# A change to a kernel

A Trainium2 kernel in raw Bass. Each change is traced through the code before it is run; then its result is given, and at the end why.

## The inputs

From the reference program:

~~~python
D_MODEL = 1024
BATCH = 1
SEQ = 256
DEPTH = 1
HEAD_DIM = 64
RMS_EPS = 1e-6
NEG_INF = -1e30
ATTN_SCALE = HEAD_DIM ** -0.5
POOL_WIDTH = 512
POOL_GROUPS = 4
POOL_GROUP_DIM = POOL_WIDTH // POOL_GROUPS
POOL_WINDOWS = (2, 4, 8, 16)
SWA_Q_HEADS = 8
SWA_KV_HEADS = 2
SWA_GROUP = SWA_Q_HEADS // SWA_KV_HEADS
SWA_WINDOW = 128
SWA_BLOCK = 128
SWA_WIDTH = SWA_Q_HEADS * HEAD_DIM
SWA_KV_WIDTH = SWA_KV_HEADS * HEAD_DIM
MOBA_HEADS = 8
MOBA_BLOCK = 256
MOBA_TOPK = 3
MOBA_Q_CHUNK = 64
MOBA_WIDTH = MOBA_HEADS * HEAD_DIM
N_BRANCH = 3
IN_SIZES = (POOL_WIDTH, POOL_WIDTH,
            SWA_WIDTH, SWA_KV_WIDTH, SWA_KV_WIDTH, SWA_WIDTH,
            MOBA_WIDTH, MOBA_WIDTH, MOBA_WIDTH, MOBA_WIDTH,
            N_BRANCH * D_MODEL)
IN_WIDTH = sum(IN_SIZES)
DEPTH_2 = 2
CHUNK = 64
LEFT_CHUNKS = 8
BAND_CHUNKS = LEFT_CHUNKS + 1
BAND = BAND_CHUNKS * CHUNK
MIX_WIDTH = D_MODEL
RWKV_WIDTH = MIX_WIDTH // 2
ATT_WIDTH = MIX_WIDTH - RWKV_WIDTH
DECAY_LORA = 64
def setup_inputs(seed=0):
    out = dict(first_inputs(seed))
    for name, value in second_inputs(seed + 1).items():
        if name != "x":
            out[name + "_2"] = value
    return out
def setup_inputs(seed=0):
    import zlib
    import numpy as np
    out = dict(_drawn_inputs(seed))
    spreads = {}
    factors = {'sink_logits': 8.0,
     'l0_a0_2': 3.565,
     'l0_k_k_2': 4.249,
     'l0_lnx_b_2': 6.618,
     'l1_pw1_b_2': 6.966,
     'l1_dw_b_2': 3.564,
     'l1_ln_b_2': 7.48,
     'l1_pw2_b_2': 4.721}
    for name, (base, spread) in spreads.items():
        noise = np.random.default_rng([zlib.crc32(name.encode()), seed]).standard_normal(out[name].shape)
        drawn = base * np.exp(spread * noise) if base else spread * noise
        out[name] = __import__('jax').numpy.asarray(drawn.astype(out[name].dtype))
    for name, factor in factors.items():
        out[name] = (out[name] * factor).astype(out[name].dtype)
    return out
~~~

## The kernel

This version passes the check below. Parts that the changes do not touch are left out, as marked.

~~~python
from contextlib import ExitStack
import math
import numpy as np
import concourse.bass as bass
from concourse import mybir
F32 = mybir.dt.float32
F32R = mybir.dt.float32r
ALU = mybir.AluOpType
ACT = mybir.ActivationFunctionType
AX_X = mybir.AxisListType.X
P = 128
T = 256
NT = T // P
DM = 1024
# ... lines 15 to 76 left out
class Plan:
# ... lines 78 to 80 left out
    def use(self, name, bank=None):
        if bank is None:
            bank = self.turn
            self.turn ^= 1
        assert name not in self.uses
        self.uses[name] = (bank, self.count[bank])
        self.count[bank] += 1
        return name
    def unit(self, kind, w, row, col, last):
        self.units.append((kind, w, row, col))
        self.done[len(self.units) - 1] = last
def plan():
# ... lines 93 to 101 left out
        for b, bank in enumerate(banks):
# ... lines 103 to 124 left out
    s.unit("T", "w_in", 0, BZ + 256, s.use("bz1"))
    t_units("cq", "w_in", CQ, 2)
    t_units("ck", "w_in", CK, 2)
    nat_units("cv", "w_in", CV, (6, 7))
    t_units("cz", "w_in", CZ, 2)
# ... lines 130 to 137 stand in the diff
    t_units("q2_", "l0_w_in_2", Q2, 2)
    t_units("k2_", "l0_w_in_2", K2, 2)
    nat_units("v2_", "l0_w_in_2", V2, (6, 7))
    for i in RW_ORDER:
        s.unit("T", "l0_w_in_2", 0, 256 * i, s.use(f"rw{i}"))
    heads(16, 8)
    for name in ("z", "a", "gg"):
        s.use(f"{name}0", 6), s.use(f"{name}1", 7)
    s.use("kn", 6), s.use("kn_b0", 7), s.use("kn_b1", 6)
# ... lines 147 to 153 stand in the diff
                s.use(f"{name}_{g}", rot % 8)
                rot += 1
# ... lines 156 to 182 left out
    for i in range(4):
        s.unit("T", "l1_pw1_2", 0, 256 * i, s.use(f"pa{i}"))
        s.unit("T", "l1_pw1_2", 0, DM + 256 * i, s.use(f"pb{i}"))
        s.use(f"taps{i}", 4 + i)
    s.use("lnm"), s.use("lnv")
    proj_out("pw", "l1_pw2_2")
    ffn("f1", "l1_ffn_up_2", "l1_ffn_down_2")
# ... lines 190 to 196 stand in the diff
GAIN = {"n0": "norm_g", "n2": "l0_norm_mix_2", "f0": "l0_norm_ffn_2", "n4": "l1_norm_mix_2",
        "f1": "l1_norm_ffn_2"}
def build(nc, A, consts_d, ext_d, out_d):
# ... lines 200 to 211 left out
    with ctx:
# ... lines 213 to 215 left out
        def E(name):
            if name not in sems:
                sems[name] = ctx.enter_context(nc.semaphore(name))
            return sems[name]
# ... lines 220 to 226 left out
        xn = sb("xn", [P, NT, DM])
# ... lines 228 to 230 left out
        small = sb("small", [P, 128])
# ... lines 232 to 249 left out
        def slot(n, count=1):
            return arena[:, n * 1024:(n + count) * 1024]
        def oslot(n, count=1):
            return over[:, n * 1024:(n + count) * 1024]
        def chunks(ap):
            return ap.rearrange("p (c t) -> p c t", t=T)
        def tiles(ap):
            return ap.rearrange("p (s n) -> p s n", s=NT)
        def vcol(name, i=0):
            return vt[:, VROW[name] + i:VROW[name] + i + 1]
        MS = small[:, 0:2]
        SS = small[:, 116:120]
        RSTD, MHALF, NMAX = small[:, 2:4], small[:, 4:6], small[:, 8:24]
        DEN, ES = small[:, 24:40], small[:, 40:56]
# ... lines 264 to 280 left out
        gate = chunks(slot(11, 2))
        merged = chunks(slot(0, 2))
# ... lines 283 to 288 stand in the diff
        rT, kT, vT = chunks(slot(0)), chunks(slot(1)), chunks(slot(2))
        xwa, xg = arena[:, 3072:3072 + T], arena[:, 3072 + T:3072 + 2 * T]
        q2, k2, v2 = chunks(slot(7)), chunks(slot(8)), tiles(slot(12))
        keep = slot(9)
# ... lines 293 to 295 left out
        LD, aT, gT = (ap.rearrange("p c t -> p (c t)") for ap in (ytmp[:, :, :], extra_t[:, :, :], chunks(slot(6))))
        kk, rk, Lc, Pprev = spare(1, 8), spare(0, 8), spare(1, 0), spare(0, 0)
        Pc, Pinv, bonus = slot(9), LD, oslot(3)
        aTil, bTil, kTil, rTil = oslot(2), slot(5), slot(1), slot(0)
# ... lines 300 to 306 left out
        def products(g):
            return slot((7, 9, 8, 12)[g])
# ... lines 309 to 313 left out
        acc = chunks(slot(0, 2))
        upad = arena[:, 2048:2048 + 8 * (PAD + T)].rearrange("p (c t) -> p c t", t=PAD + T)
        lnsq = chunks(slot(5, 2))
        lnmean, lnsd = slot(7)[:, 0:T], slot(7)[:, T:2 * T]
# ... lines 318 to 324 left out
        def bank(name):
            return banks[:, PL.uses[name][0], :]
        def wait_full(eng, name):
            b, n = PL.uses[name]
            eng.wait_ge(filled[b], n + 1)
        def wait_empty(eng, name):
            b, n = PL.uses[name]
            eng.wait_ge(emptied[b], n + 1)
        def full(name):
            return filled[PL.uses[name][0]]
        def empty(name):
            return emptied[PL.uses[name][0]]
# ... lines 337 to 358 left out
        def combo_cols(g):
            tt, par = divmod(g, 2)
            return [(tt, par + 2 * i) for i in range(4)]
# ... lines 362 to 368 left out
        def _(sp):
            for s in range(NT):
                sp.dma_start(xn[:, s, :], A["x"][0, s * P:(s + 1) * P, :]).then_inc(E("x_loaded"), 16)
# ... lines 372 to 383 left out
            sp.dma_start(out_d[0].rearrange("(s p) n -> p s n", p=P), xn[:, :, :]).then_inc(E("out_stored"), 16)
            sp.wait_ge(E("out_stored"), 16)
        @block.gpsimd
        def _(pool):
            nc.gpsimd.memset(MHALF, -0.5).then_inc(E("pool_consts"), 1)
            nc.gpsimd.memset(EPSG, 64e-5).then_inc(E("pool_consts"), 1)
# ... lines 390 to 401 stand in the diff
            rstd(2)
# ... lines 403 to 420 left out
            pool.dma_start(gfin, bass.AP(tensor=A["final_norm_g"].tensor, offset=0, ap=[[0, P], [1, DM]]))\
                .then_inc(E("gain_loaded"), 16)
# ... lines 423 to 429 left out
            for i in range(2):
                for j in range(2):
# ... lines 432 to 445 stand in the diff
            pool.dma_start(lora[64:128, 1, :], A["l0_a2_2"]).then_inc(E("lora_loaded"), 16)
# ... lines 447 to 450 left out
            wait_empty(pool, "bo1")
            for c in range(4):
                nc.gpsimd.tensor_scalar(chunks(bonus)[:, c, :], chunks(bonus)[:, c, :], vcol("l0_lnx_b_2", c), None,
                                        ALU.add).then_inc(E("bonus_shifted"), 1)
# ... lines 455 to 475 left out
            pool.dma_start(gfin, bass.AP(tensor=A["final_norm_2"].tensor, offset=0, ap=[[0, P], [1, DM]]))\
                .then_inc(E("gain_loaded"), 16)
            rstd(2)
        @block.scalar
        def _(act):
            chain = [0]
            unit = [0]
            ysplit = [0]
            def mark(ins):
                chain[0] += 1
                ins.then_inc(E("act_steps"), 1)
            def sync():
                act.wait_ge(E("act_steps"), chain[0])
            def split(u):
# ... lines 490 to 494 left out
                nc.scalar.activation(wh[:, u % WBUFS, :], raw[:, u % RAWS, :], ACT.Copy).then_inc(E("hi_split"), 1)
            def next_unit():
                split(unit[0] + 2)
                unit[0] += 1
            def copy_out(dst, name, cols=512, scale=1.0):
                wait_full(act, name)
                src = bank(name)[:, 0:cols]
# ... lines 502 to 508 stand in the diff
                for t, c in order:
                    if residual:
                        wait_empty(act, f"{residual}_{2 * t + c}" if residual.startswith("dn") else f"{residual}{c}_{t}")
# ... lines 512 to 517 stand in the diff
                    for i in range(2):
                        k = 2 * q + i
                        nc.scalar.activation(xh[:, k, :], bank(f"{tag}_t{q}")[:, i * T:(i + 1) * T], ACT.Copy,
                                             scale=vcol(GAIN[tag], k)).then_inc(E("norm_hi"), 1)
            def silu_tanh(name, k):
# ... lines 523 to 525 left out
                nc.scalar.activation(thb[:, k % 2, 0:512], bank(name), ACT.Tanh, scale=0.5).then_inc(E("silu_tanh"), 1)
# ... lines 527 to 532 left out
            def exps(a):
# ... lines 534 to 536 left out
                for i, (lo, hi) in enumerate(((0, P), (P, 384))):
                    nc.scalar.activation(att[:, a % 2, lo:hi], att[:, a % 2, lo:hi], ACT.Exp, bias=m[:, i:i + 1],
                                         accum_out=DEN[:, 2 * k + i:2 * k + i + 1]).then_inc(E("exp_done"), 1)
# ... lines 540 to 542 left out
            def heads_step(s, base, n, with_unit=True):
                if 1 <= s <= n:
# ... lines 545 to 548 left out
                    nc.scalar.activation(ptb[:, a % 2, :], bank(f"pt{a}")[:, 0:384], ACT.Copy).then_inc(emptied[4], 1)
# ... lines 550 to 610 left out
            def step():
                s = next(heads, None)
                if s is None:
                    next_unit()
                else:
                    heads_step(s, 0, 16)
# ... lines 617 to 635 left out
            for m in range(3):
                for i in range(4):
# ... lines 638 to 641 left out
                    else:
                        wait_empty(act, f"pr{m - 1}_{i}")
                    nc.scalar.activation(gate[:, 2 * i:2 * i + 2, :], chunks(bank(name)), ACT.Tanh, scale=0.5)\
                        .then_inc(empty(name), 1)
                    step()
                for i in range(2):
                    step()
            for k in range(8):
                act.wait_ge(E("merged"), k // 2 + 1)
                nc.scalar.activation(xh[:, k, :], merged[:, k, :], ACT.Copy, scale=0.5).then_inc(E("merged_hi"), 1)
            if STOP < 2:
# ... lines 653 to 661 stand in the diff
            for i in range(2):
                next_unit()
# ... lines 664 to 673 left out
            for n, u in enumerate(RW_ORDER):
# ... lines 675 to 678 left out
                for j in range(2):
                    nc.scalar.activation(thb[:, n % 2, 257 * j + 1:257 * j + 257], bank(name)[:, j * T:(j + 1) * T],
                                         ACT.Copy, scale=vcol("l0_shift_mu_2", 2 * u + j)).then_inc(E("mu_part"), 1)
                heads_step(n, 16, 8, with_unit=n < 6)
                if n == 0:
                    wait_empty(act, "rw6")
                    nc.scalar.activation(xwa[0:64, :], xwa[0:64, :], ACT.Tanh).then_inc(E("xw_tanh"), 1)
                    nc.scalar.activation(xg, xg, ACT.Tanh, scale=0.5).then_inc(E("xg_tanh"), 1)
# ... lines 687 to 794 left out
            def taps_out(i):
# ... lines 796 to 798 left out
                for j in range(2):
                    ins = nc.scalar.activation(ytmp[:, 1, j * T:(j + 1) * T], bank(f"taps{i}")[:, j * T:(j + 1) * T],
                                               ACT.Identity, scale=0.5, bias=vcol("l1_dw_b_2", 2 * i + j))
                    if j:
                        ins.then_inc(empty(f"taps{i}"), 1)
# ... lines 804 to 806 left out
            for i in range(4):
# ... lines 808 to 810 left out
                for tag, dst, fn, scale, bias in (("pa", ytmp, ACT.Identity, 1.0, lambda c: vcol("l1_pw1_b_2", c)),
# ... lines 812 to 815 left out
                    for j in range(2):
                        ins = nc.scalar.activation(dst[:, 0, j * T:(j + 1) * T], bank(f"{tag}{i}")[:, j * T:(j + 1) * T],
                                                   fn, scale=scale, bias=bias(2 * i + j))
                        if j:
                            ins.then_inc(empty(f"{tag}{i}"), 1)
                        else:
                            mark(ins)
# ... lines 823 to 825 left out
                    tap_diagonals(i + 1)
# ... lines 827 to 849 stand in the diff
                return
            ffn("f1", FF_STEPS, "pw")
            squares("dnf1")
        @block.vector
        def _(dve):
            chain = [0]
            unit = [0]
            ysplit = [0]
            def mark(ins):
                chain[0] += 1
                ins.then_inc(E("dve_steps"), 1)
                return chain[0]
            def sync(n=None):
                dve.wait_ge(E("dve_steps"), n or chain[0])
            def split(u):
# ... lines 865 to 869 left out
                nc.vector.tensor_tensor(wl[:, u % WBUFS, :], raw[:, u % RAWS, :], wh[:, u % WBUFS, :].bitcast(F32),
                                        ALU.subtract).then_inc(E("lo_split"), 1)
# ... lines 872 to 874 left out
            norms = [0]
            xsplits = [0]
            def scale_rows(natural_gain=False):
                for s in range(NT):
                    dve.wait_ge(E("rstd_ready"), norms[0] + s + 1)
                    if natural_gain:
                        nc.vector.scalar_tensor_tensor(out=xn[:, s, :], in0=xn[:, s, :], scalar=RSTD[:, s:s + 1],
                                                       in1=gfin, op0=ALU.mult, op1=ALU.mult)\
                            .then_inc(E("out_ready" if natural_gain == 2 else "normed_natural"), 1)
                    else:
                        nc.vector.tensor_scalar(scratch[:, s * DM:(s + 1) * DM], xn[:, s, :], RSTD[:, s:s + 1], None,
                                                ALU.mult).then_inc(E("rows_scaled"), 1)
                norms[0] += NT
# ... lines 888 to 911 left out
            def scores(a):
# ... lines 913 to 917 left out
                src = bank(f"sc{a}")
# ... lines 919 to 997 left out
            def step():
                if head[0] < 18:
                    heads_step(head[0], 0, 16)
# ... lines 1001 to 1016 left out
            for m in range(3):
# ... lines 1018 to 1020 left out
                for i in range(2):
                    step()
                    for j in range(2):
# ... lines 1024 to 1028 left out
                        nc.vector.scalar_tensor_tensor(out=dst, in0=gate[:, 2 * q:2 * q + 2, :], scalar=1.0,
                                                       in1=chunks(bank(name)), op0=ALU.add, op1=ALU.mult)\
                            .then_inc(empty(name), 1)
                        if m:
# ... lines 1033 to 1037 left out
                            nc.vector.tensor_tensor(merged[:, 2 * q:2 * q + 2, :], merged[:, 2 * q:2 * q + 2, :], dst,
                                                    ALU.add).then_inc(E("merged" if m == 2 else "gated"), 1)
                    after()
            for k in range(8):
                dve.wait_ge(E("merged_hi"), k + 1)
                nc.vector.scalar_tensor_tensor(out=xl[:, k, :], in0=merged[:, k, :], scalar=0.5,
                                               in1=xh[:, k, :].bitcast(F32), op0=ALU.mult, op1=ALU.subtract)\
# ... lines 1045 to 1051 stand in the diff
                            next_unit()
                    for s in range(NT):
                        name = f"{tag}{c}_{s}"
# ... lines 1055 to 1065 stand in the diff
                next_unit()
            dve.wait_ge(E("band_ready"), 1)
            next_unit()
            for n, u in enumerate(RW_ORDER):
                dve.wait_ge(E("mu_part"), 2 * n + 2)
                name = f"rw{u}"
                for j in range(2):
# ... lines 1073 to 1077 left out
                    if j:
                        ins.then_inc(empty(name), 1)
# ... lines 1080 to 1085 left out
                if n == 0:
                    dve.wait_ge(E("xg_tanh"), 1)
                    nc.vector.tensor_scalar(xg, xg, 1.0, 0.5, ALU.add, ALU.mult).then_inc(E("xg_ready"), 1)
                elif n == 2:
# ... lines 1090 to 1097 left out
                    nc.vector.tensor_tensor_scan(Lc, keep, LD, 0.0, ALU.mult, ALU.add).then_inc(E("cumulated"), 1)
                elif n == 3:
                    dve.wait_ge(E("cumulated"), 1)
                    nc.vector.tensor_tensor(Pprev, Lc, LD, ALU.subtract).then_inc(E("prev_log"), 1)
                    wait_empty(dve, "kn")
                    mark(nc.vector.tensor_scalar(rk[:, 0:T], rk[:, 0:T], 1e-12, None, ALU.max))
                    sync()
                    nc.vector.reciprocal(rk[:, 0:T], rk[:, 0:T]).then_inc(E("key_norms"), 1)
                elif n == 5:
                    for i in range(2):
                        h = slice(512 * i, 512 * i + 512)
# ... lines 1109 to 1139 stand in the diff
            sync()
            wait_full(dve, "sc23")
# ... lines 1142 to 1146 left out
            nc.vector.tensor_tensor(by_chunk(kHat), by_chunk(kTil), pcb, ALU.mult).then_inc(E("scaled_keys"), 1)
            nc.vector.tensor_tensor(bTil, aT, Pinv, ALU.mult).then_inc(E("scaled_keys"), 1)
            dve.wait_ge(E("scaled_keys"), 3)
            nc.vector.tensor_tensor(by_chunk(bHat), by_chunk(bTil), pcb, ALU.mult).then_inc(E("scaled_keys"), 1)
            nc.vector.tensor_tensor(rTil, rTil, Pc, ALU.mult).then_inc(E("scaled_keys"), 1)
            for i in range(2):
                wait_full(dve, f"bo{i}")
                nc.vector.tensor_tensor(bonus[:, 512 * i:512 * i + 512], bank(f"bo{i}"), slot(2)[:, 512 * i:512 * i + 512],
# ... lines 1155 to 1161 stand in the diff
                m = const(mask).rearrange("p (o t) -> p o t", o=1).broadcast_to([P, 4, P])
                ins = nc.vector.tensor_tensor(four(dst), four(bank(use)), m, ALU.mult)
                if last:
                    ins.then_inc(empty(use), 1)
                else:
                    mark(ins)
            for pair in range(2):
                for name, who in INVERSE:
                    for g in (2 * pair, 2 * pair + 1):
# ... lines 1171 to 1175 left out
                        if name == "GN":
# ... lines 1177 to 1182 left out
                            nc.vector.tensor_tensor(four(ts[4]), four(ts[0]), idb, ALU.add).then_inc(E("series_begun"), 1)
# ... lines 1184 to 1187 left out
                        elif name == "D2":
                            nc.vector.tensor_copy(ts[3], bank(use)).then_inc(empty(use), 1)
                        elif name in ("X2", "X4", "X8"):
# ... lines 1191 to 1194 left out
                            nc.vector.tensor_tensor(ts[4], ts[4], bank(use), ALU.add).then_inc(empty(use), 1)
                        elif name == "ZZ":
                            tt, par = divmod(g, 2)
                            wait_empty(dve, f"Z1_{g}")
                            nc.vector.tensor_tensor(Z[:, :, tt, par::2, :].rearrange("p w h d -> p h w d"),
                                                    bank(use).rearrange("p (h w d) -> p h w d", h=4, w=2),
                                                    ts[0].rearrange("p (h w d) -> p h w d", h=4, w=2), ALU.add)\
                                .then_inc(empty(use), 1)
# ... lines 1203 to 1205 left out
            for c in range(NCH):
# ... lines 1207 to 1217 left out
                for i, (par, _) in enumerate(halves):
                    wait_full(dve, f"sa{par}{c}")
# ... lines 1220 to 1237 stand in the diff
                wait_full(dve, f"gm{i}")
                nc.vector.scalar_tensor_tensor(out=slot(2)[:, 512 * i:512 * i + 512], in0=bank(f"gm{i}"), scalar=-1.0 / HD,
                                               in1=LD[:, 512 * i:512 * i + 512], op0=ALU.mult, op1=ALU.add)\
                    .then_inc(empty(f"gm{i}"), 1)
# ... lines 1242 to 1244 left out
            nc.vector.reciprocal(slot(9)[:, 0:T], slot(9)[:, 0:T]).then_inc(E("group_rstd"), 1)
# ... lines 1246 to 1250 left out
            for i in range(2):
                wait_full(dve, f"gv_b{i}")
                nc.vector.tensor_tensor(y2[i], y2[i], bank(f"gv_b{i}"), ALU.mult).then_inc(empty(f"gv_b{i}"), 1)
# ... lines 1254 to 1257 left out
            for i in range(2):
                nc.vector.tensor_tensor(y2[i], y2[i], shift[i], ALU.add).then_inc(E("rwkv_out"), 1)
            for i in range(2):
                dve.wait_ge(E("rwkv_hi"), i + 1)
                nc.vector.tensor_tensor(yl[:, 2 * i:2 * i + 2, :], chunks(slot(2))[:, 2 * i:2 * i + 2, :],
                                        yh[:, 2 * i:2 * i + 2, :].bitcast(F32), ALU.subtract).then_inc(E("rwkv_lo"), 1)
# ... lines 1264 to 1306 left out
            for i in range(4):
                dve.wait_ge(E("glu"), i + 1)
                for tap in range(PE_TAPS, TAPS):
                    for c in (2 * i, 2 * i + 1):
                        src, w = upad[:, c, tap:tap + T], dwt[:, tap * 8 + c:tap * 8 + c + 1]
# ... lines 1312 to 1323 left out
                for j in range(2):
                    c = 2 * i + j
                    sync(taps[c])
                    nc.vector.scalar_tensor_tensor(out=acc[:, c, :], in0=acc[:, c, :], scalar=0.5,
                                                   in1=ytmp[:, 1, j * T:(j + 1) * T], op0=ALU.mult, op1=ALU.add)\
# ... lines 1329 to 1348 stand in the diff
                                                 ALU.mult, ALU.add))
                sync()
# ... lines 1351 to 1361 stand in the diff
            sync()
            add_residual("pw")
# ... lines 1364 to 1366 left out
            dve.wait_ge(E("gain_loaded"), 32)
            scale_rows(2)
        @block.tensor
        def _(pe):
            mm = nc.tensor.matmul
            seen = [0] * 8
            unit = [0]
            def take(name):
                b, n = PL.uses[name]
                assert n == seen[b], name
                seen[b] += 1
                if n:
                    pe.wait_ge(emptied[b], n)
                return bank(name)
            def give(ins, name):
                ins.then_inc(full(name), 1)
            def wait_chunk(source, k):
                if source == "merged":
                    pe.wait_ge(E("merged_lo"), k + 1)
                elif source == "ln":
                    pe.wait_ge(E("ln_lo"), k // 2 + 1)
# ... lines 1388 to 1453 left out
            rows_scaled = [0]
# ... lines 1455 to 1535 left out
            def step():
                s = next(heads, None)
                if s is not None:
                    heads_step(s, 0, 16)
                if s == 7:
                    wait_empty(pe, "cq0"), wait_empty(pe, "cq1"), wait_empty(pe, "ck0"), wait_empty(pe, "ck1")
                if s == 9:
                    wait_empty(pe, "cv0"), wait_empty(pe, "cv1")
# ... lines 1544 to 1597 left out
            for n, u in enumerate(RW_ORDER):
# ... lines 1599 to 1617 left out
                elif n == 3:
                    pe.wait_ge(E("kk_squares"), 1)
                    head_rows("kn", rk)
                elif n == 5:
                    pe.wait_ge(E("unfold_loaded"), 16)
                    pe.wait_ge(E("key_norms"), 1)
# ... lines 1624 to 1630 stand in the diff
            if STOP < 4:
                return
            for name, src, n in (("an", aTil, 1), ("vn", slot(2), 0), ("kn", kHat, 2), ("bn", bHat, 4)):
                if n:
                    pe.wait_ge(E("scaled_keys"), n)
                for tt in range(NT):
                    out = take(f"nat_{name}{tt}")
                    for p in range(4):
                        ins = nc.tensor.transpose(out[:, p * P:(p + 1) * P], src[:, p * T + tt * P:p * T + tt * P + P], ident)
                    give(ins, f"nat_{name}{tt}")
# ... lines 1641 to 1651 stand in the diff
                for name, _ in INVERSE:
                    for g in (2 * pair, 2 * pair + 1):
                        ts = tset[g % 2]
                        for need in needs.get(name, ()):
# ... lines 1656 to 1661 stand in the diff
                                return ap[:, i * P:(i + 1) * P]
                            o = m(out)
                            if name == "GN":
                                ins = mm(o, htile(bTil, tt, h), htile(aTil, tt, h), start=True, stop=True)
                            elif name == "GA":
# ... lines 1667 to 1682 left out
            for tt in range(NT):
                out = take(f"wt{tt}")
                for p in range(4):
                    ins = nc.tensor.transpose(out[:, p * P:(p + 1) * P], Z[:, 0, tt, 2 * p:2 * p + 2, :].rearrange("p h d -> p (h d)"), ident)
# ... lines 1687 to 1692 stand in the diff
                def state_mms(par, left, right, start):
                    for p in range(4):
                        h = 2 * p + par
                        hc = slice(h * HD, (h + 1) * HD)
                        ins = mm(bank(f"st{'eo'[par]}{c}")[HD * par:HD * par + HD, p * HD:(p + 1) * HD],
                                 left[rows, tt, hc], right[rows, tt, hc], start=start and p == 0, stop=not start and p == 3)
                    return ins
                for par in range(2):
# ... lines 1701 to 1705 left out
                    for p in range(4):
                        ins = mm(out[rows, p * HD:(p + 1) * HD], WT[hp:hp + HD, p, c * C:(c + 1) * C],
                                 S(c)[hp:hp + HD, p * HD:(p + 1) * HD], start=True, stop=True)
                    give(ins, tag)
# ... lines 1710 to 1722 stand in the diff
                        give(state_mms(par, Bn, SA, False), f"st{'eo'[par]}{c}")
            wait_empty(pe, f"sae{NCH - 1}"), wait_empty(pe, f"sao{NCH - 1}")
            for g in range(4):
                wait_empty(pe, f"A3_{g}"), wait_empty(pe, f"A4_{g}")
                out = take(f"y{g // 2}") if g % 2 == 0 else bank(f"y{g // 2}")
# ... lines 1728 to 1835 left out
~~~

## The check

Each version is built for the chip and then run in the instruction-level simulator with its race detector on. The run must end, and the outputs must be finite and agree with the reference within bounds. A version can fail by a data race, a semaphore race, a deadlock, NaN or inf, wrong values, a read of memory that it has not written, or a refusal by the build. The simulator fills memory that was never written with NaN and refuses most reads of bytes that still belong to an earlier tile.

## Change 1, to the kernel above

~~~diff
--- before.py
+++ after.py
@@ -130,8 +130,8 @@
     for m, w in enumerate(("w_proj_a", "w_proj_b", "w_proj_c")):
         t_units(f"g{m}_", "w_in", GATES + m * DM, 4)
         for i in range(2):
-            s.use(f"pr{m}_{2 * i}")
-            s.unit("TH", w, 0, 512 * i, s.use(f"pr{m}_{2 * i + 1}"))
+            s.use(f"pr{m}_{2 * i}", 6)
+            s.unit("TH", w, 0, 512 * i, s.use(f"pr{m}_{2 * i + 1}", 7))
     heads(0, 16)
     proj_out("wo", "w_out")
     norm("n2")
@@ -147,7 +147,7 @@
     s.use("bo0", 7), s.use("bo1", 6)
     for name in ("an", "vn", "kn", "bn"):
         s.use(f"nat_{name}0"), s.use(f"nat_{name}1")
-    rot = 0
+    rot = 2
     for pair in range(2):
         for name, _ in INVERSE:
             for g in (2 * pair, 2 * pair + 1):
@@ -190,7 +190,7 @@
     return s
 STOP = 99
 RW_ORDER = (6, 2, 3, 0, 1, 4, 5)
-PRODUCTS_AT = {1: 0, 3: 1, 5: 2, 6: 3}
+PRODUCTS = [(name, g) for g in range(4) for name in ("A3", "A4")]
 PE_TAPS = 12
 DOWN = {"f0": "l0_ffn_down_2", "f1": "l1_ffn_down_2"}
 UP = {"f0": "l0_ffn_up_2", "f1": "l1_ffn_up_2"}
@@ -283,6 +283,9 @@
         vrows = arena[:, 6 * 1024:6 * 1024 + P]
         dwrows = arena[:, 6 * 1024 + P:6 * 1024 + 3 * P]
         scratch = slot(11, 2)
+        gained = slot(1, 2)
+        SSG = small[:, 122:126]
+        R12 = small[:, 126:128]
         gfin = slot(5)
         band = arena[:, 4096:6144].rearrange("p (h m) -> p h m", h=8)
         extr = arena[0:8, 3 * 1024:3 * 1024 + 384]
@@ -390,12 +393,30 @@
             nc.gpsimd.memset(EPSL, 1e-5).then_inc(E("pool_consts"), 1)
             pool.wait_ge(E("pool_consts"), 1)
             norms = [0]
+            tiny = [0]
+            def step(ins):
+                tiny[0] += 1
+                ins.then_inc(E("mean_square"), 1)
+                pool.wait_ge(E("mean_square"), tiny[0])
+            def two_rstds():
+                for t in range(NT):
+                    col = slice(t, t + 1)
+                    pool.wait_ge(E("squares_summed"), 4 * norms[0] + (6, 8)[t])
+                    step(nc.gpsimd.tensor_scalar(MS[:, col], SS[:, 2 * t:2 * t + 1], SS[:, 2 * t + 1:2 * t + 2], 1e-6,
+                                                 ALU.add, ALU.add))
+                    step(nc.gpsimd.tensor_tensor(RSTD[:, col], MS[:, col], MHALF[:, 0:1], ALU.pow))
+                    step(nc.gpsimd.tensor_scalar(MS[:, col], SSG[:, 2 * t:2 * t + 1], SSG[:, 2 * t + 1:2 * t + 2],
+                                                 RSTD[:, col], ALU.add, ALU.mult))
+                    step(nc.gpsimd.tensor_scalar(MS[:, col], MS[:, col], RSTD[:, col], 1e-6, ALU.mult, ALU.add))
+                    step(nc.gpsimd.tensor_tensor(R12[:, col], MS[:, col], MHALF[:, 0:1], ALU.pow))
+                    nc.gpsimd.tensor_tensor(R12[:, col], R12[:, col], RSTD[:, col], ALU.mult)\
+                        .then_inc(E("rstd_ready"), 1)
+                norms[0] += 2
             def rstd(first):
                 for t in range(NT):
                     pool.wait_ge(E("squares_summed"), 4 * norms[0] + (first, 4)[t])
-                    nc.gpsimd.tensor_scalar(MS[:, t:t + 1], SS[:, 2 * t:2 * t + 1], SS[:, 2 * t + 1:2 * t + 2], 1e-6,
-                                            ALU.add, ALU.add).then_inc(E("mean_square"), 1)
-                    pool.wait_ge(E("mean_square"), 2 * norms[0] + t + 1)
+                    step(nc.gpsimd.tensor_scalar(MS[:, t:t + 1], SS[:, 2 * t:2 * t + 1], SS[:, 2 * t + 1:2 * t + 2], 1e-6,
+                                                 ALU.add, ALU.add))
                     nc.gpsimd.tensor_tensor(RSTD[:, t:t + 1], MS[:, t:t + 1], MHALF[:, 0:1], ALU.pow)\
                         .then_inc(E("rstd_ready"), 1)
                 norms[0] += 1
@@ -432,14 +453,13 @@
                     nc.gpsimd.memset(thb[:, i, 257 * j:257 * j + 1], 0.0).then_inc(E("shift_zeroed"), 1)
             if STOP < 2:
                 return
-            rstd(3)
-            pool.wait_ge(E("normed_natural"), 2)
+            two_rstds()
+            pool.wait_ge(E("gained"), 4)
             pool.wait_ge(E("rel_stored"), 16)
             pool.dma_start(band, bass.AP(tensor=ext_d.tensor, offset=1, ap=[[1, P], [384, 8], [1, T]]))\
                 .then_inc(E("band_loaded"), 16)
             pool.wait_ge(E("band_loaded"), 16)
             nc.gpsimd.memset(band[0:64, :, 0:64], NEG).then_inc(E("band_ready"), 1)
-            rstd(2)
             wait_full(pool, "n2_t2")
             wait_full(pool, "n2_t3")
             pool.dma_start(lora[0:64, 0, :], A["l0_w2_2"]).then_inc(E("lora_loaded"), 16)
@@ -502,7 +522,7 @@
                 if len(dst.shape) == 3:
                     src = src.rearrange("p (a b) -> p a b", a=dst.shape[1])
                 nc.scalar.activation(dst, src, ACT.Copy, scale=scale).then_inc(empty(name), 1)
-            def squares(residual=None):
+            def squares(residual=None, gain=False):
                 order = [(0, 0), (0, 1), (1, 0), (1, 1)]
                 if residual and not residual.startswith("dn"):
                     order = [(0, 0), (1, 0), (0, 1), (1, 1)]
@@ -512,6 +532,11 @@
                     nc.scalar.activation(scratch[:, t * DM + c * 512:t * DM + c * 512 + 512],
                                          xn[:, t, 512 * c:512 * c + 512], ACT.Square, scale=DM ** -0.5,
                                          accum_out=SS[:, 2 * t + c:2 * t + c + 1]).then_inc(E("squares_summed"), 1)
+                    if gain:
+                        act.wait_ge(E("gained"), 2 * c + t + 1)
+                        h = slice(t * DM + c * 512, t * DM + c * 512 + 512)
+                        nc.scalar.activation(slot(6, 2)[:, h], gained[:, h], ACT.Square, scale=DM ** -0.5,
+                                             accum_out=SSG[:, 2 * t + c:2 * t + c + 1]).then_inc(E("squares_summed"), 1)
             def split_norm(tag):
                 for q in range(4):
                     wait_full(act, f"{tag}_t{q}")
@@ -653,9 +678,7 @@
                 return
             for _ in range(3):
                 next_unit()
-            squares("wo")
-            act.wait_ge(E("normed_natural"), 2)
-            squares()
+            squares("wo", gain=True)
             split_norm("n2")
             if STOP < 3:
                 return
@@ -827,23 +850,26 @@
             taps_out(3)
             if STOP < 8:
                 return
-            wait_full(act, "lnm")
-            nc.scalar.activation(lnmean, bank("lnm")[:, 0:T], ACT.Copy, scale=1.0 / DM).then_inc(empty("lnm"), 1)
             for k in range(4):
-                act.wait_ge(E("ln_centred"), k + 1)
+                if k == 3:
+                    wait_empty(act, "lnm")
+                else:
+                    act.wait_ge(E("ln_centred"), k + 1)
                 nc.scalar.activation(lnsq[:, 2 * k:2 * k + 2, :], acc[:, 2 * k:2 * k + 2, :], ACT.Square)\
                     .then_inc(E("ln_squares"), 1)
             wait_full(act, "lnv")
             nc.scalar.activation(lnsd, bank("lnv")[:, 0:T], ACT.Sqrt, scale=1.0 / DM, bias=EPSL).then_inc(empty("lnv"), 1)
-            for k in range(4):
+            def ln_tanh(k):
                 act.wait_ge(E("ln_divided"), k + 1)
                 for c in (2 * k, 2 * k + 1):
                     nc.scalar.activation(lnsq[:, c, :], acc[:, c, :], ACT.Tanh, scale=hln[:, c:c + 1],
                                          bias=hln[:, 8 + c:9 + c]).then_inc(E("ln_tanh"), 1)
-            for k in range(4):
+            def ln_hi(k):
                 act.wait_ge(E("ln_silu"), k + 1)
                 nc.scalar.activation(xh[:, 2 * k:2 * k + 2, :], lnsq[:, 2 * k:2 * k + 2, :], ACT.Copy, scale=0.5)\
                     .then_inc(E("ln_hi"), 1)
+            ln_tanh(0), ln_tanh(1), ln_hi(0), ln_hi(1)
+            ln_tanh(2), ln_tanh(3), ln_hi(2), ln_hi(3)
             for _ in range(4):
                 next_unit()
             if STOP < 9:
@@ -1045,7 +1071,7 @@
                     .then_inc(E("merged_lo"), 1)
             if STOP < 2:
                 return
-            def add_residual(tag, split_before=0):
+            def add_residual(tag, split_before=0, gain=False):
                 for c in range(2):
                     for i in range(2):
                         if 2 * c + i >= split_before:
@@ -1055,11 +1081,23 @@
                         wait_full(dve, name)
                         nc.vector.tensor_tensor(xn[:, s, 512 * c:512 * c + 512], xn[:, s, 512 * c:512 * c + 512],
                                                 bank(name), ALU.add).then_inc(empty(name), 1)
-            add_residual("wo", split_before=1)
-            dve.wait_ge(E("gain_loaded"), 16)
-            scale_rows(1)
-            scale_rows()
+                        if gain:
+                            dve.wait_ge(E("gain_loaded"), 16)
+                            wait_empty(dve, name)
+                            nc.vector.tensor_tensor(gained[:, s * DM + 512 * c:s * DM + 512 * c + 512],
+                                                    xn[:, s, 512 * c:512 * c + 512], gfin[:, 512 * c:512 * c + 512],
+                                                    ALU.mult).then_inc(E("gained"), 1)
+            add_residual("wo", split_before=1, gain=True)
+            dve.wait_ge(E("gained"), 4)
+            for s in range(NT):
+                dve.wait_ge(E("rstd_ready"), norms[0] + s + 1)
+                nc.vector.tensor_scalar(scratch[:, s * DM:(s + 1) * DM], gained[:, s * DM:(s + 1) * DM], R12[:, s:s + 1], None,
+                                        ALU.mult).then_inc(E("rows_scaled"), 1)
+            norms[0] += NT
             split_norm("n2")
+            for s in range(NT):
+                mark(nc.vector.tensor_scalar(xn[:, s, :], gained[:, s * DM:(s + 1) * DM], RSTD[:, s:s + 1], None, ALU.mult))
+            sync()
             if STOP < 3:
                 return
             for i in range(6):
@@ -1109,31 +1147,31 @@
                         wait_full(dve, f"kn_b{i}")
                         nc.vector.tensor_tensor(kk[:, h], kk[:, h], bank(f"kn_b{i}"), ALU.mult)\
                             .then_inc(empty(f"kn_b{i}"), 1)
+                elif n == 6:
                     for c in range(4):
                         mark(nc.vector.tensor_scalar(chunks(rk)[:, c, :], chunks(aT)[:, c, :], 1.0, vcol("l0_k_a_2", c),
                                                      ALU.subtract, ALU.mult))
                     sync()
                     mark(nc.vector.scalar_tensor_tensor(out=slot(1), in0=rk, scalar=1.0, in1=slot(1), op0=ALU.add,
                                                         op1=ALU.mult))
-                    sync()
-                    mark(nc.vector.tensor_tensor(rk, slot(0), slot(1), ALU.mult))
-                    sync()
-                    for c in range(4):
-                        nc.vector.tensor_scalar(chunks(rk)[:, c, :], chunks(rk)[:, c, :], vcol("l0_r_k_2", c), None,
-                                                ALU.mult).then_inc(E("bonus_terms"), 1)
-                    wait_empty(dve, "kn_b0")
-                    wait_empty(dve, "kn_b1")
-                    mark(nc.vector.tensor_tensor(aT, aT, kk, ALU.mult))
             wait_full(dve, "rw5")
             for n in range(7, 10):
                 heads_step(n, 16, 8)
                 heads_after(n, 16, 8)
                 if n == 7:
+                    sync()
+                    mark(nc.vector.tensor_tensor(rk, slot(0), slot(1), ALU.mult))
                     dve.wait_ge(E("decay_exps"), 4)
+                    wait_empty(dve, "kn_b0")
+                    wait_empty(dve, "kn_b1")
                     nc.vector.scalar_tensor_tensor(out=aTil, in0=kk, scalar=-1.0, in1=Pprev, op0=ALU.mult, op1=ALU.mult)\
                         .then_inc(E("scaled_keys"), 1)
                 elif n == 8:
                     sync()
+                    for c in range(4):
+                        nc.vector.tensor_scalar(chunks(rk)[:, c, :], chunks(rk)[:, c, :], vcol("l0_r_k_2", c), None,
+                                                ALU.mult).then_inc(E("bonus_terms"), 1)
+                    mark(nc.vector.tensor_tensor(aT, aT, kk, ALU.mult))
                     mark(nc.vector.tensor_tensor(slot(1), slot(1), Pinv, ALU.mult))
             if STOP < 4:
                 return
@@ -1155,7 +1193,7 @@
                                         ALU.mult).then_inc(empty(f"bo{i}"), 1)
             next_unit()
             wait_empty(dve, "bo1")
-            wait_empty(dve, "nat_vn1")
+            wait_full(dve, "nat_bn1")
             def four(ap):
                 return ap.rearrange("p (h t) -> p h t", h=4)
             def masked(dst, use, mask, last=True):
@@ -1220,18 +1258,16 @@
                     dst = SA[pb:pb + C, tt, :].rearrange("p (h d) -> p h d", h=8)[:, i::2, :]
                     nc.vector.tensor_tensor(dst, bank(f"sa{par}{c}")[pb:pb + C, 0:256].rearrange("p (h d) -> p h d", h=4),
                                             Z[pb:pb + C, 1, tt, i::2, :], ALU.add).then_inc(empty(f"sa{par}{c}"), 1)
-                if c in PRODUCTS_AT:
-                    g = PRODUCTS_AT[c]
-                    for i, tag in enumerate(("A3", "A4")):
-                        use = f"{tag}_{g}"
-                        wait_full(dve, use)
-                        masked(products(g)[:, 512 * i:512 * i + 512], use, "upinc32")
                 if c < NCH - 1:
                     for par, rows in halves:
                         wait_full(dve, f"st{par}{c}")
                         sync()
                         nc.vector.tensor_tensor(S(c + 1)[rows], bank(f"st{par}{c}")[rows, 0:256], thb[rows, 0, 0:256],
                                                 ALU.add).then_inc(empty(f"st{par}{c}"), 1)
+                tag, g = PRODUCTS[c]
+                wait_full(dve, f"{tag}_{g}")
+                off = 512 * (tag == "A4")
+                masked(products(g)[:, off:off + 512], f"{tag}_{g}", "upinc32")
             wait_empty(dve, "y1")
             wait_empty(dve, "y0")
             for i in range(2):
@@ -1329,20 +1365,23 @@
                         .then_inc(E("convolved"), 1)
             if STOP < 8:
                 return
-            wait_empty(dve, "lnm")
+            wait_full(dve, "lnm")
             def on_pairs(col):
                 return col.rearrange("p (o t) -> p o t", o=1).broadcast_to([P, 2, T])
             for k in range(4):
-                nc.vector.tensor_tensor(acc[:, 2 * k:2 * k + 2, :], acc[:, 2 * k:2 * k + 2, :], on_pairs(lnmean), ALU.subtract)\
-                    .then_inc(E("ln_centred"), 1)
+                ins = nc.vector.scalar_tensor_tensor(out=acc[:, 2 * k:2 * k + 2, :], in0=on_pairs(bank("lnm")[:, 0:T]),
+                                                     scalar=-1.0 / DM, in1=acc[:, 2 * k:2 * k + 2, :], op0=ALU.mult,
+                                                     op1=ALU.add)
+                ins.then_inc(empty("lnm") if k == 3 else E("ln_centred"), 1)
             wait_empty(dve, "lnv")
-            dve.wait_ge(E("ln_centred"), 4)
+            dve.wait_ge(E("ln_centred"), 3)
+            wait_empty(dve, "lnm")
             mark(nc.vector.reciprocal(lnsd, lnsd))
             sync()
-            for k in range(4):
+            def ln_divide(k):
                 nc.vector.tensor_tensor(acc[:, 2 * k:2 * k + 2, :], acc[:, 2 * k:2 * k + 2, :], on_pairs(lnsd), ALU.mult)\
                     .then_inc(E("ln_divided"), 1)
-            for k in range(4):
+            def ln_silu(k):
                 dve.wait_ge(E("ln_tanh"), 2 * k + 2)
                 for c in (2 * k, 2 * k + 1):
                     mark(nc.vector.tensor_scalar(acc[:, c, :], acc[:, c, :], vcol("l1_ln_w_2", c), vcol("l1_ln_b_2", c),
@@ -1351,11 +1390,13 @@
                 nc.vector.scalar_tensor_tensor(out=lnsq[:, 2 * k:2 * k + 2, :], in0=lnsq[:, 2 * k:2 * k + 2, :], scalar=1.0,
                                                in1=acc[:, 2 * k:2 * k + 2, :], op0=ALU.add, op1=ALU.mult)\
                     .then_inc(E("ln_silu"), 1)
-            for k in range(4):
+            def ln_lo(k):
                 dve.wait_ge(E("ln_hi"), k + 1)
                 nc.vector.scalar_tensor_tensor(out=xl[:, 2 * k:2 * k + 2, :], in0=lnsq[:, 2 * k:2 * k + 2, :], scalar=0.5,
                                                in1=xh[:, 2 * k:2 * k + 2, :].bitcast(F32), op0=ALU.mult,
                                                op1=ALU.subtract).then_inc(E("ln_lo"), 1)
+            ln_divide(0), ln_divide(1), ln_silu(0), ln_silu(1), ln_lo(0), ln_lo(1)
+            ln_divide(2), ln_divide(3), ln_silu(2), ln_silu(3), ln_lo(2), ln_lo(3)
             dve.wait_ge(E("pw2b_loaded"), 16)
             for s in range(NT):
                 mark(nc.vector.tensor_tensor(xn[:, s, :], xn[:, s, :], pw2b, ALU.add))
@@ -1624,7 +1665,7 @@
                     unfold_rows("kn_b", rk)
             for n in range(7, 10):
                 heads_step(n, 16, 8)
-                if n == 8:
+                if n == 9:
                     pe.wait_ge(E("bonus_terms"), 4)
                     for i in range(2):
                         give(mm(take(f"bo{i}"), head_ones, rk[:, 512 * i:512 * i + 512], start=True, stop=True), f"bo{i}")
@@ -1641,11 +1682,7 @@
             def htile(ap, tt, h):
                 hp = HD * (h % 2)
                 return ap[hp:hp + HD, (h // 2) * T + tt * P:(h // 2) * T + tt * P + P]
-            wait_empty(pe, "bo1")
-            wait_empty(pe, "nat_vn1")
-            wait_empty(pe, "nat_kn1"), wait_empty(pe, "nat_an1"), wait_empty(pe, "nat_an0")
-            wait_empty(pe, "nat_vn0"), wait_empty(pe, "nat_kn0"), wait_empty(pe, "nat_bn0"), wait_empty(pe, "nat_bn1")
-            pe.wait_ge(E("scaled_keys"), 5)
+            pe.wait_ge(E("scaled_keys"), 3)
             needs = {"AV": ("GA",), "N2": ("GD", "GN"), "D2": ("AV",), "N4": ("N2", "D2"), "X2": (), "D4": ("N4",),
                      "X4": ("D4", "X2"), "D8": (), "X8": ("D8", "X4"), "Z1": ("X8", "AV"), "EZ": ("Z1",), "ZZ": ("EZ",)}
             for pair in range(2):
@@ -1656,6 +1693,9 @@
                             wait_empty(pe, f"{need}_{g}")
                         if name == "X2":
                             pe.wait_ge(E("series_begun"), g + 1)
+                        elif name in ("AV", "Z1") and g < 2:
+                            for t2 in range(NT):
+                                wait_empty(pe, f"nat_{'vn' if name == 'AV' else 'an'}{t2}")
                         out = take(f"{name}_{g}")
                         for i, (tt, h) in enumerate(combo_cols(g)):
                             def m(ap):
@@ -1687,6 +1727,10 @@
                 give(ins, f"wt{tt}")
             wait_empty(pe, "wt0"), wait_empty(pe, "wt1")
             pe.wait_ge(E("state_zeroed"), 1)
+            pe.wait_ge(E("scaled_keys"), 5)
+            for name in ("kn", "bn"):
+                for t2 in range(NT):
+                    wait_empty(pe, f"nat_{name}{t2}")
             for c in range(NCH):
                 tt, pb = c // 4, 32 * (c % 4)
                 rows = slice(pb, pb + C)
@@ -1710,13 +1754,12 @@
                     if c < NCH - 1:
                         take(f"st{'eo'[par]}{c}")
                         state_mms(par, Kn, Vn, True)
-                if c in PRODUCTS_AT:
-                    g = PRODUCTS_AT[c]
-                    for tag, src in (("A3", bTil), ("A4", kTil)):
-                        out = take(f"{tag}_{g}")
-                        for i, (t2, h) in enumerate(combo_cols(g)):
-                            ins = mm(out[:, i * P:(i + 1) * P], htile(src, t2, h), htile(rTil, t2, h), start=True, stop=True)
-                        give(ins, f"{tag}_{g}")
+                tag, g = PRODUCTS[c]
+                out = take(f"{tag}_{g}")
+                for i, (t2, h) in enumerate(combo_cols(g)):
+                    ins = mm(out[:, i * P:(i + 1) * P], htile(bTil if tag == "A3" else kTil, t2, h), htile(rTil, t2, h),
+                             start=True, stop=True)
+                give(ins, f"{tag}_{g}")
                 if c < NCH - 1:
                     for par in range(2):
                         wait_empty(pe, f"sa{'eo'[par]}{c}")
~~~

### Trace

1. Hunks in order.
- Plan: `pr{m}_*` move to banks 6 and 7; `rot` starts at 2; `PRODUCTS` replaces `PRODUCTS_AT`.
- Buffers: `gained` = slots 1-2, `SSG` = small 122:126, `R12` = small 126:128.
- Pool: `step`, `two_rstds`, `mean_square` counting; the `normed_natural` wait becomes `gained` 4.
- ACT: `squares(gain=True)` with junk output in slots 6-7; layer-norm order changed.
- DVE: gained rows, deferred `xn`, bonus work spread over n = 6, 7, 8; `nat_vn1` empty becomes `nat_bn1` full; one product per chunk; `lnm` consumed from PSUM.
- PE: `bo` at n = 9, fewer waits before the inverse, new waits at AV, Z1 and the state loop, one product per chunk.

2. Banks of `pr`. Two uses leave `turn` as two toggles did, so later automatic uses keep their bank. Can banks 6 and 7 break `assert n == seen[b]`? `heads(0, 16)` is planned after the `pr` uses but run among them. In layer two, `kn` (bank 6) is planned after `heads(16, 8)` yet taken at n = 3, before its later head steps, so the same `heads` function cannot hold bank 6 out of order; `kn_b0` says the same for bank 7. `cv0`, `cv1` precede. The order closes.

3. Mean-square arithmetic. With `squares("wo", gain=True)` the order is (0,0), (1,0), (0,1), (1,1), two increments each: t=0 is complete at 6, t=1 at 8. After the first norm, `norms[0]` is 1, so `two_rstds` waits for 10 and 12. Then `norms[0] += 2` makes 3, and 4*3 = 12 matches the total. `mean_square` is counted by `tiny`, used on one engine and waited at once.
`MS = (SSG0+SSG1)*r1`, then `*r1 + 1e-6`, power -0.5, times r1: this is r2*r1. `gained*R12` is thus the second normalised row, and `gained*RSTD` the first. Values agree with the replaced pair of norms. The operands are fp32 SBUF columns, legal on GpSimd.

4. Who writes `gained` before ACT reads it? DVE runs c outer, s inner, so the increment for (c,s) is number 2c+s+1; ACT waits `2 * c + t + 1`. DVE waits `wait_empty(dve, name)` before reading its own new `xn`, and `gain_loaded` 16 before `gfin`. Its `dve.wait_ge(E("gained"), 4)` covers the later reads.
`rstd_ready` for row s implies both squares of that row, so writing `scratch` row s does not meet ACT's junk writes there. The second row waits for 12 likewise.

5. Is `gained` over something live? `merged` is slots 0-1. A full `wo` bank implies that the matmuls waited for all `merged_lo`, which wait for `merged_hi`; all merged readers are done. Later `kT`, `vT` share slots 1-2, but the last `gained` readers are the marked `xn` writes, followed by `sync()` before the `rw` stage on DVE. `xn` is overwritten only after ACT's squares, through `rstd_ready`.
Slots 6-7 as junk: `q2` and `gT` come from later matmuls behind n2. The use of `vrows`/`dwrows` lies in left-out lines; nothing printed shows them live here.
`SSG` and `R12` end at column 128 of `small [P, 128]`; where EPSG and EPSL stand is left out.

6. Band DMA covers slots 4-5, including `gfin`. Pool waits `gained` 4, so DVE's gain reads are over. `rel_stored` stays. No printed wait on `normed_natural` remains, and `rstd_ready` drops by two together with DVE's `norms[0] += NT`. This closes.

7. Bonus work. At n = 5 DVE waits full for both `kn_b`, so PE has finished reading `rk`. At n = 6 `rk` is overwritten, synced, and slot 1 updated. At n = 7 `sync()` precedes `rk = slot0*slot1`, and both `kn_b` empties precede the read of `kk`. At n = 8 `sync()` precedes the four `bonus_terms`, `aT *= kk`, and `slot(1) *= Pinv`; the earlier read of slot 1 is synced, and `decay_exps` 4 was awaited at n = 7. `bTil` follows the next `sync()`.
PE reads `rk` at n = 9 behind `bonus_terms` 4. Could this deadlock? DVE's terms come after its head step 8, and PE issues head step 9 before its wait, so DVE lacks nothing it needs from behind that wait.

8. PE waits removed. Increments of `scaled_keys`: aTil 1, kHat 2, bTil 3, bHat 4, rTil 5. GN needs bTil and aTil: 3 suffices, and kTil is older than kHat. rTil is first read by the products, after the new wait for 5. `nat_vn` is awaited at AV for g 0 and 1, `nat_an` at Z1, `nat_kn`/`nat_bn` before the state loop; these are before the reads whose names show. Operands of lines 1667 to 1682 are left out.
DVE's `wait_full(dve, "nat_bn1")` means all transposes reading aTil, slot 2, kHat, bHat have finished, as matmuls complete in program order by the Trainium skill's TensorE page. ACT or whoever empties nat banks is not held by DVE's new wait more than before: PE ran all of nat before the inverse already. `rot = 2` keeps the first pair's GN off banks 0 and 1 where nat copies may linger; `take` guards every reuse anyway.

9. Products. `PRODUCTS` is A3_0, A4_0, A3_1, ... A4_3: eight entries, NCH = 256/32 = 8. Order per tag equals the old order. c = 0: PE sends A3_0 between the Kn and Bn parts of the open state group; is that group's bank touched? `start` matmuls clear bits of a whole bank on the quadrants they write, here all four, so it would matter. A state bank shared by A3 would have to match `take`'s count in mid-group; take waits for the bank to be emptied, and the old loop also put both tags inside open groups at c = 1, 3, 5, 6. The bank numbers are left out; no conflict is shown.
DVE at c does sa, st, product; PE does sa, Kn, product, waits sa empty, Bn. At c = 2, A3_1 needs A3_0 emptied at the end of DVE's c = 0: free. At c = 7 there is no st; A4_3 is issued, then masked. No cycle. `products(0)` into slot 7 follows full A3_0, which implies all earlier PE reads are over.

10. Layer norm. DVE reads `bank("lnm")` as a stride-0 pair broadcast, one PSUM input and one SBUF input, legal on VectorE. Result is acc - sum/DM. k = 0..2 raise `ln_centred` to 3; k = 3 raises the bank's empty count once. ACT waits 1, 2, 3, then `wait_empty(act, "lnm")`: the matching chunk each time. DVE waits for both before dividing. The last op releases the bank; earlier reads on the strictly FIFO VectorE queue are behind it.

11. The two-half order: DVE div0, div1, silu0, silu1, lo0, lo1, div2... ACT tanh0, tanh1, hi0, hi1, tanh2... silu0 needs `ln_tanh` 2, hi0 needs `ln_silu` 1, lo0 needs `ln_hi` 1, tanh2 needs `ln_divided` 3, issued after lo1, which needs `ln_hi` 2. Every need precedes. silu k writes `acc` only after both tanh reads of k. Tanh overwrites `lnsq` after `lnv` was full and emptied, so PE is done with the squares.

12. No fault is found. The riskiest new access is `gained` in slots 1-2, read by three phases; it closes by `dve.wait_ge(E("gained"), 4)` and the `sync()` after the `xn` writes. Remaining doubt lies in aliases of slots 6-7 and of `tset` in left-out lines. The forecast is a pass.

Verdict before the run: it passes the check (chance of passing: 80 in 100).

### Result

The version passed the check.

## Why change 1 passed

A near version deadlocked:

~~~text
DeadlockException: Deadlock detected!
simulate(): machine quiescent with 57 timeline(s) still parked — deadlock:
  core 0 I-1577: parked on SemWait { wait: SyncWait { sync_type: semaphore, id: 100, ant_name: Some("filled0"), wait_mode: sem_ge_imm, wait_value: Some(58), wait_reg: None }, receive_overhead_ns: 8 }
  core 0 I-264: parked on SemWait { wait: SyncWait { sync_type: semaphore, id: 122, ant_name: Some("lo_split"), wait_mode: sem_ge_imm, wait_value: Some(103), wait_reg: None }, receive_overhead_ns: 0 }
[cut]
~~~

From that version to this one:

~~~diff
--- before.py
+++ after.py
@@ -852,5 +852,8 @@
                 return
             for k in range(4):
-                act.wait_ge(E("ln_centred"), k + 1)
+                if k == 3:
+                    wait_empty(act, "lnm")
+                else:
+                    act.wait_ge(E("ln_centred"), k + 1)
                 nc.scalar.activation(lnsq[:, 2 * k:2 * k + 2, :], acc[:, 2 * k:2 * k + 2, :], ACT.Square)\
                     .then_inc(E("ln_squares"), 1)
@@ -1370,7 +1373,8 @@
                                                      scalar=-1.0 / DM, in1=acc[:, 2 * k:2 * k + 2, :], op0=ALU.mult,
                                                      op1=ALU.add)
-                ins.then_inc(E("ln_centred"), 1)
+                ins.then_inc(empty("lnm") if k == 3 else E("ln_centred"), 1)
             wait_empty(dve, "lnv")
-            dve.wait_ge(E("ln_centred"), 4)
+            dve.wait_ge(E("ln_centred"), 3)
+            wait_empty(dve, "lnm")
             mark(nc.vector.reciprocal(lnsd, lnsd))
             sync()
~~~

The easiest place to break was the release of the PSUM bank of `lnm`. Before the change, ACT copied the bank out with `.then_inc(empty("lnm"), 1)`. The change deletes that copy and lets DVE read `bank("lnm")[:, 0:T]` in four instructions, so the release has to move with the reader.

The line that keeps it right is `ins.then_inc(empty("lnm") if k == 3 else E("ln_centred"), 1)`. The fourth and last read releases the bank once. `ln_centred` then reaches only 3, so ACT uses `wait_empty(act, "lnm")` for k = 3, and DVE waits for 3 plus `wait_empty(dve, "lnm")`.

The near version raised `ln_centred` four times and never raised the bank's `emptied` semaphore for the use `lnm`. By the code, `take` waits with `pe.wait_ge(emptied[b], n)`, where n counts all earlier uses of the bank. With one release missing, a later `take` of that bank never passes. No fill follows, and the wait on `filled0` for 58 and the one on `lo_split` for 103 stay parked. That `filled0` belongs to the bank of `lnm` is likely but not shown; the printed part of the message names neither `lnm` nor an `emptied` semaphore.

The deciding rule, one release per planned use, comes from the kernel's own code.

The trace in hindsight. The forecast was right. Step 10 decided it: it counted "k = 3 raises the bank's empty count once" and matched ACT's waits 1, 2, 3 and then `wait_empty(act, "lnm")`. It did not say what a lost release would do to a later `take`, and step 12 named `gained` as the riskiest access instead.



Steps 5, 8 and 9 left open the aliases of slots 6-7, the operands of the omitted inverse lines and the banks of A3 and A4. The pass settles these in the simulator for this build; no chip run is shown. Step 2 inferred the banks of `heads` from printed uses of `kn`, without its left-out body.

To carry over. When a change removes the engine copy that released a PSUM bank and lets another engine read the bank directly, check that the new last reader raises that bank's `emptied` count exactly once, and that waits on the semaphore it no longer raises are recounted.
